# Two-layer trunk: attention, gated FFN, delta network, gated FFN, final norm

A Trainium2 kernel in Tile, and a series of changes to it. Each change is traced through the code, then its result is given.

`Trunk.run` executes attention, a gated FFN, a gated delta network and a second FFN, then a final norm. `dense` multiplies F32R high and low halves with three matmuls per tile, accumulating in PSUM `big` tiles of two banks or `bank` tiles of one. For the FFN, `UpProjection.tokens` scales the rows of `h` in place, part by part, and forms seven operands (`11`, `21`, `t1` to `t4`, `22`), while `start(2)` begins the products of the first two row blocks early. `UpProjection.run` combines seven half-size products per block, holding each `p25` tile until its `p2` and `p5` have been added. Tile inserts the semaphores, gives each tile a slot at its first write, and uses `ahead` only as a scheduling priority.

## The inputs

The reference program's inputs, by name, type and shape:

~~~text
x: float32 [1, 1024, 1024]
norm_mix: float32 [2, 1024]
norm_ffn: float32 [2, 1024]
norm_final: float32 [1024]
attn_w_in: float32 [1, 1024, 2560]
attn_q_norm: float32 [1, 128]
attn_k_norm: float32 [1, 128]
attn_w_out: float32 [1, 1024, 1024]
gdn_w_in: float32 [1, 1024, 6208]
gdn_conv_w: float32 [1, 5, 4096]
gdn_conv_b: float32 [1, 4096]
gdn_a_log: float32 [1, 2, 16]
gdn_dt_bias: float32 [1, 2, 16]
gdn_o_norm: float32 [1, 128]
gdn_w_out: float32 [1, 2048, 1024]
ffn_w_up: float32 [2, 1024, 5632]
ffn_conv_w: float32 [2, 3, 5632]
ffn_conv_b: float32 [2, 5632]
ffn_w_down: float32 [2, 2816, 1024]
~~~

## The kernel

This version passes the check below. Parts that the changes do not touch are left out, as marked.

~~~python
from contextlib import ExitStack, contextmanager
from functools import partial
import numpy as np
import concourse.bass as bass
import concourse.tile as tile
from concourse import mybir
from concourse.bass_utils import run_bass_kernel_spmd
F32 = mybir.dt.float32
F32R = mybir.dt.float32r
F16 = mybir.dt.float16
AF = mybir.ActivationFunctionType
ALU = mybir.AluOpType
AX = mybir.AxisListType
PSUM = bass.MemoryType.PSUM
DRAM = bass.MemoryType.DRAM
P = 128
S = 1024
D = 1024
KT = D // P
NC = S // P
NH = 8
EPS = 1e-6
NFF = 22
G_FIRST, G_MORE = 6, 21
LAG = 2
RAWS = 7
H2 = S // 2
HALVES = (slice(0, H2), slice(H2, S))
PARTS = (slice(0, H2), slice(H2, H2 + 2 * P), slice(H2 + 2 * P, S))
Q32 = [slice(32 * i, 32 * i + 32) for i in range(4)]
def flat(t):
    return t.rearrange("p a b -> p (a b)")
class Trunk:
    def __init__(self, ctx, tc, ap):
        self.tc, self.nc, self.ap = tc, tc.nc, ap
        nc = self.nc
        pool = lambda **k: ctx.enter_context(tc.tile_pool(reuse_waits="tile", **k))
# ... lines 38 to 43 left out
        self.ones = self.const.tile([P, 1], F32, name="ones")
        nc.vector.memset(self.ones, 1.0)
        self.ident = self.load("ident", [P, P])
        self.power = self.const.tile([P, 16], F32, name="power")
# ... lines 48 to 51 left out
    def load(self, name, shape, pool=None, src=None, bufs=None):
        t = (pool or self.const).tile(list(shape), F32, name=name, bufs=bufs)
        self.nc.sync.dma_start(out=t, in_=self.ap[name] if src is None else src)
        return t
    def base(self, i, dtype=F32R):
        return self.bp.tile([P, S], dtype, name=f"base{i}")
    def big(self):
        return self.mm.tile([P, S], F32, name="mm")
    def bank(self):
        return getattr(self, self.ring).tile([P, H2], F32, name=self.ring)
    @contextmanager
    def ahead(self, n):
        tc = self.tc
        p = tc.cur_priority
        q = tc.cur_priority = p - n * 100000
        yield
        tc.cur_priority = p + tc.cur_priority - q
    def banks(self, **bufs):
        ctx = ExitStack()
        for n, b in bufs.items():
            setattr(self, n, ctx.enter_context(self.tc.tile_pool(reuse_waits="tile", name=n, bufs=b, space=PSUM)))
        return ctx
    def spill(self, name, src, shape=(P, S)):
        t = self.dram.tile(list(shape), F32, name=name)
        self.nc.sync.dma_start(out=t, in_=src)
        return t
    def split(self, src, hi, lo, engine=None):
        self.nc.scalar.copy(out=hi, in_=src)
        (engine or self.nc.vector).tensor_tensor(out=lo, in0=src, in1=hi.bitcast(F32), op=ALU.subtract)
    def weights(self, src, raws=None):
        kt, n = src.shape[1], src.shape[2]
        step = H2 // n
        out = []
        for k in range(0, kt, step):
            c = min(step, kt - k)
            raw = (raws or self.wp).tile([P, H2], F32, name="w_raw", bufs=RAWS if raws else 2)[:, :c * n]
            hi, lo = (t[:, :c * n] for t in self.pair(self.wp, "w", H2))
            self.nc.sync.dma_start(out=raw, in_=src[:, k:k + c].rearrange("p k n -> p (k n)"))
            self.split(raw, hi, lo)
            out += [(hi[:, i * n:(i + 1) * n], lo[:, i * n:(i + 1) * n]) for i in range(c)]
        return out
    def dense(self, acc, w, ys, halves=HALVES, apart=False, first=True, last=True):
        if apart:
            for hs in halves:
                self.dense(acc[:, hs], w, ys, [hs])
            return
        n = len(ys)
        one = len(halves) == 1
        for k, ((hi, lo), (yh, yl)) in enumerate(zip(w, ys)):
            for t, (a, y) in enumerate(((hi, yh), (hi, yl), (lo, yh))):
                for hs in halves:
                    self.nc.tensor.matmul(acc if one else acc[:, hs], lhsT=a, rhs=y[:, hs],
                                          start=(first and k + t == 0), stop=(last and k == n - 1 and t == 2))
    def pair(self, pool, tag="y", w=S):
        return (pool.tile([P, w], F32R, name=tag + "h"), pool.tile([P, w], F32R, name=tag + "l"))
    def rstd(self, tot, n, pool, tag="rs"):
        nc = self.nc
        w = tot.shape[-1]
        v, r = (pool.tile([P, w], F32, name=f"{tag}{i}_{w}", bufs=2) for i in range(2))
        nc.vector.tensor_scalar(out=v, in0=tot, scalar1=1.0 / n, scalar2=EPS, op0=ALU.mult, op1=ALU.add)
        nc.gpsimd.tensor_tensor(out=r, in0=v, in1=self.power[:, :w], op=ALU.pow)
        return r
    def lane_sums(self, acc, sq):
        for j in range(sq.shape[-1] // P):
            self.nc.tensor.matmul(acc[:, j:j + 1], lhsT=sq[:, j * P:(j + 1) * P], rhs=self.ones,
                                  start=True, stop=True)
    def spread(self, r, bc=None):
        bc = self.bank() if bc is None else bc
        for j in range(r.shape[-1]):
            self.nc.tensor.matmul(bc[:, j * P:(j + 1) * P], lhsT=r[:, j:j + 1].to_broadcast([P, P]), rhs=self.ident,
                                  start=True, stop=True)
        return bc
    def squares(self, x, cs, k):
        nc = self.nc
        if k == 0:
            nc.scalar.activation(out=self.ssq[:, cs], in_=x, func=AF.Square)
        else:
            sq = self.sqp.tile([P, H2], F32, name="sq", bufs=2)[:, :cs.stop - cs.start]
            nc.scalar.activation(out=sq, in_=x, func=AF.Square)
            nc.vector.tensor_tensor(out=self.ssq[:, cs], in0=self.ssq[:, cs], in1=sq, op=ALU.add)
    def open_squares(self, pool):
        self.sqp = pool
        self.ssq = pool.tile([P, S], F32, name="ssq")
    def scales(self, cs, tot, bc):
        self.lane_sums(tot, self.ssq[:, cs])
        return self.spread(self.rstd(tot[:, 0:(cs.stop - cs.start) // P], D, self.sqp), bc)
    def scaled(self, y, x, gain, bc):
        self.nc.vector.scalar_tensor_tensor(out=y, in0=x, scalar=gain, in1=bc, op0=ALU.mult, op1=ALU.mult)
    def norm(self, h, gain, ys=None, out=None):
        nc = self.nc
        for i, hs in enumerate(HALVES):
            with self.ahead(1 - i):
                acc = self.big()
                bc = self.scales(hs, *(acc[:, b] for b in HALVES))
            for k in range(KT):
                y = self.sqp.tile([P, H2], F32, name="y", bufs=2)
                self.scaled(y, h[k][:, hs], gain[:, k:k + 1], bc)
                if out is not None:
                    out(k, i, y)
                else:
                    self.split(y, ys[k][0][:, hs], ys[k][1][:, hs], nc.gpsimd if k % 2 else nc.vector)
    def rope(self, acc, gain, swap_gain, sq, tmp):
        nc = self.nc
        raw = tmp.tile([P, S], F32, name="t")
        sw = tmp.tile([P, S], F32, name="t")
        nc.scalar.copy(out=raw, in_=acc)
        nc.scalar.activation(out=sq, in_=acc, func=AF.Square)
        for j in range(4):
            nc.sync.dma_start(out=sw[Q32[j]], in_=raw[Q32[j ^ 1]])
        nc.vector.scalar_tensor_tensor(out=raw, in0=raw, scalar=gain, in1=self.cos, op0=ALU.mult, op1=ALU.mult)
        nc.vector.scalar_tensor_tensor(out=sw, in0=sw, scalar=swap_gain, in1=self.sin, op0=ALU.mult, op1=ALU.mult)
        nc.vector.tensor_tensor(out=raw, in0=raw, in1=sw, op=ALU.add)
        return raw
    def attention(self):
        nc, tc, ap = self.nc, self.tc, self.ap
        w = ap["attn_in"]
        with ExitStack() as ctx, ExitStack() as right:
            kv = right.enter_context(tc.tile_pool(reuse_waits="tile", name="kv", bufs=1, side="right"))
            tmp = right.enter_context(tc.tile_pool(reuse_waits="tile", name="tmp", bufs=5, side="right"))
# ... lines 171 to 173 left out
            vh = kv.tile([P, NC, 256], F32R, name="vh")
            vl = kv.tile([P, NC, 256], F32R, name="vl")
            scale = kv.tile([P, NH, NC], F32, name="scale")
            qd, gd = [], []
            with tc.tile_pool(reuse_waits="tile", name="yp", bufs=KT) as yp, tc.tile_pool(reuse_waits="tile", name="rp", bufs=1) as rp:
                self.open_squares(rp)
                for i, hs in enumerate(HALVES):
                    for k in range(KT):
                        nc.sync.dma_start(out=o[k][:, hs], in_=ap["xT"][k][:, hs])
                        self.squares(o[k][:, hs], hs, k)
                self.cos = self.load("cos", [P, S], rp)
                self.sin = self.load("sin", [P, S], rp)
                ys = [self.pair(yp) for _ in range(KT)]
                self.norm(o, self.gain_mix[:, 0], ys)
                def proj(i, **how):
                    acc = self.big()
                    self.dense(acc, self.weights(w[i]), ys, **how)
                    return acc
                def keys(j, acc):
                    sq = tmp.tile([P, S], F32, name="t")
                    r = self.rope(acc, gains[:, 2:3], gains[:, 3:4], sq, tmp)
                    kp = self.pair(kv, f"k{j}")
                    tot = self.bank()
                    self.lane_sums(tot, sq)
                    rk = self.rstd(tot[:, :NC], P, tmp)
                    for i, hs in enumerate(HALVES):
                        bc = self.spread(rk[:, 4 * i:4 * i + 4])
                        nc.vector.tensor_tensor(out=r[:, hs], in0=r[:, hs], in1=bc, op=ALU.mult)
                    self.split(r, *kp)
                    ks.append(kp)
                def queries(h, acc):
                    sq = tmp.tile([P, S], F32, name="t")
                    r = self.rope(acc, gains[:, 0:1], gains[:, 1:2], sq, tmp)
                    tot = self.bank()
                    self.lane_sums(tot, sq)
                    nc.vector.tensor_scalar(out=scale[:, h], in0=self.rstd(tot[:, :NC], P, tmp),
                                            scalar1=float(P) ** -0.5, scalar2=None, op0=ALU.mult)
                    qd.append(self.spill(f"qd{h}", r))
                def gate(h, acc):
                    sg = tmp.tile([P, S], F32, name="t")
                    nc.scalar.activation(out=sg, in_=acc, func=AF.Sigmoid)
                    gd.append(self.spill(f"gd{h}", sg))
                acc = [proj(NH + j, apart=True) for j in range(2)]
                keys(0, acc[0])
                accs = [self.bank() for _ in range(4)]
                for k in range(0, KT, 2):
                    for (hi, lo), (yh, yl) in zip(self.weights(ap["attn_v"][:, k:k + 2]), ys[k:k + 2]):
                        for i in range(NC):
                            for n, (a, b) in enumerate(((yh, hi), (yl, hi), (yh, lo))):
                                nc.tensor.matmul(accs[i // 2][:, i % 2 * 256:(i % 2 + 1) * 256],
                                                 lhsT=a[:, i * P:(i + 1) * P], rhs=b, start=(yh is ys[0][0] and i % 2 + n == 0),
                                                 stop=(yh is ys[-1][0] and i % 2 == 1 and n == 2))
                for i in range(4):
                    self.split(accs[i], flat(vh[:, 2 * i:2 * i + 2]), flat(vl[:, 2 * i:2 * i + 2]))
                last = partial(keys, 1, acc[1])
                for h in range(NH):
# ... lines 230 to 239 left out
            olo = ctx.enter_context(tc.tile_pool(reuse_waits="tile", name="olo", bufs=1))
            with tc.tile_pool(reuse_waits="tile", name="qp", bufs=2) as qp, tc.tile_pool(reuse_waits="tile", name="pt", bufs=4) as ptp:
                ys = heads.run(olo, qp, ptp)
            right.close()
            self.out_proj(lambda m: ap["attn_out"][m], ys, lambda m: ap["xT"][m])
    def out_proj(self, w, ys, res):
        self.open_operands()
        self.open_h()
        with self.tc.tile_pool(reuse_waits="tile", name="ot", bufs=2) as ot:
            for i, cs in enumerate(PARTS):
                n = cs.stop - cs.start
                for m in range(KT):
                    acc = self.bank()[:, :n]
                    self.dense(acc, self.weights(w(m), ot), ys, [cs])
                    r = ot.tile([P, H2], F32, name="res")[:, :n]
                    self.nc.sync.dma_start(out=r, in_=res(m)[:, cs])
                    self.nc.vector.tensor_tensor(out=self.h[m][:, cs], in0=acc, in1=r, op=ALU.add)
                    self.squares(self.h[m][:, cs], cs, m)
    def open_operands(self):
        self.ops = ExitStack()
        pool = self.ops.enter_context(self.tc.tile_pool(reuse_waits="tile", name="ops", bufs=1, side="right"))
        self.b = {n: [self.pair(pool, f"{n}{k}", H2) for k in range(4)] for n in ("11", "21", "t1", "t2")}
    def ffn_layer(self, layer):
        nc, tc, ap = self.nc, self.tc, self.ap
        gd = [self.dram.tile([P, S], F32, name=f"g{layer}_{f}") for f in range(NFF)]
        xd = [self.dram.tile([P, S], F32, name=f"xf{layer}_{k}") for k in range(KT)]
# ... lines 266 to 268 left out
        with ExitStack() as ctx:
            gs = GatedRows(self, gd, ctx)
            with tc.tile_pool(reuse_waits="tile", name="us", bufs=1) as us:
# ... lines 272 to 274 left out
                with tc.tile_pool(reuse_waits="tile", name="up", bufs=2) as pool:
# ... lines 276 to 295 left out
    def gates(self, ys, dp, tmp):
        nc, ap = self.nc, self.ap
        rows = tmp.tile([P, S], F32, name="t")[:64]
# ... lines 299 to 310 left out
        tri = dp.tile([P, 4, P], F32, name="pr", bufs=6)[:, :2]
# ... lines 312 to 314 left out
        wide = dp.tile([P, 4, 2, P], F32, name="o", bufs=3)
# ... lines 316 to 320 left out
        work = lambda: dp.tile([P, 4, P], F32, name="w", bufs=6)
# ... lines 322 to 343 left out
        self.egc, self.negc, self.ebias, self.egl, self.yds = (
            dp.tile([P, 2, P], F32, name=n) for n in ("egc", "negc", "ebias", "egl", "yds"))
# ... lines 346 to 357 left out
        self.grow = self.dram.tile([2, P, P], F32, name="grow")
        for d in range(2):
            nc.sync.dma_start(out=self.grow[d], in_=rs[:, d])
    def conv5(self, acc, c, tmp):
        nc = self.nc
        t = tmp.tile([P, S], F32, name="t")
        nc.scalar.activation(out=t, in_=acc, func=AF.Identity, scale=c[:, 2:3], bias=c[:, 5:6])
        for i, sh in ((0, -2), (1, -1), (3, 1), (4, 2)):
            o, a = (t[:, -sh:], acc[:, :S + sh]) if sh < 0 else (t[:, :S - sh], acc[:, sh:])
            nc.vector.scalar_tensor_tensor(out=o, in0=a, scalar=c[:, i:i + 1], in1=o, op0=ALU.mult, op1=ALU.add)
        nc.scalar.activation(out=t, in_=t, func=AF.Silu)
        return t
    def gdn_in(self, j, ys, tmp, dp):
        nc = self.nc
        w, cw = self.ap["gdn_in"], self.cw5
        pk = self.dram.tile([NC, P, 5, P], F32, name=f"pk{j}")
        self.pk.append(pk)
        def proj(i):
            acc = self.big()
            self.dense(acc, self.weights(w[i]), ys, apart=(j == 0))
            return acc
        def put(i, t):
            nc.sync.dma_start(out=pk[:, :, i].rearrange("n p c -> p n c"), in_=t.rearrange("p (n c) -> p n c", n=NC))
        def natural(t, i):
            for h in range(2):
                pt = self.bank()
                for n in range(4):
                    nc.tensor.transpose(out=pt[:, n * P:(n + 1) * P], in_=t[:, h * H2 + n * P:h * H2 + (n + 1) * P],
                                        identity=self.ident)
                r = tmp.tile([P, H2], F32, name="h", bufs=2)
                nc.scalar.copy(out=r, in_=pt)
                nc.sync.dma_start(out=pk[4 * h:4 * h + 4, :, i].rearrange("n p c -> p n c"),
                                  in_=r.rearrange("p (n c) -> p n c", n=4))
        kq = [self.conv5(proj(c), cw[:, c], tmp) for c in (8 + j, j)]
        with self.ahead(2):
            tot = self.bank()
            for i in range(2):
                for h, hs in enumerate(HALVES):
                    sq = tmp.tile([P, H2], F32, name="h", bufs=2)
# ... lines 397 to 399 left out
            self.rq.append(dp.tile([P, NC, 2], F32, name="rq", bufs=2))
# ... lines 401 to 403 left out
            rd = self.dram.tile([NC, P], F32, name=f"rd{j}")
            nc.sync.dma_start(out=rd.rearrange("n p -> p n"), in_=r[:, :NC])
            for h, hs in enumerate(HALVES):
                bc = tmp.tile([P, H2], F32, name="h", bufs=2)
# ... lines 408 to 413 left out
            for i in (1, 0):
                kks[i], qks[i] = (dp.tile([P, H2], F32, name=n, bufs=3) for n in ("kks", "qks"))
# ... lines 416 to 434 left out
    def gate_rows(self, i, acc, tmp):
        z = tmp.tile([P, S], F32, name="t")
        self.nc.scalar.activation(out=z, in_=acc, func=AF.Silu)
        self.zd[i] = self.spill(f"zd{i}", z)
    def decay(self, j, d, kks, qks, dp):
        nc = self.nc
        ah, al, prs = {}, {}, {}
        for i in (range(4) if d == 0 else range(3, -1, -1)):
            if i // 2 not in ah:
                ah[i // 2], al[i // 2] = (dp.tile([P, 8, P], F16, name=n, bufs=3) for n in ("ah", "al"))
            pr = prs[i] = dp.tile([P, 4, P], F32, name="pr", bufs=6)
# ... lines 446 to 454 left out
            at = dp.tile([P, 4, P], F32, name="at", bufs=1)
# ... lines 456 to 461 left out
    def delta_buffers(self, dp):
        nc = self.nc
        self.zb = {n: dp.tile([P, 16, P], F16, name=n, bufs=1) for n in ("ax", "bx", "t0", "w0")}
# ... lines 465 to 472 left out
        for n, w in (("mask4", P), ("id32", 32), ("ident", P)):
            t = self.load(n, [P, w], dp) if n != "ident" else self.ident
            half[n] = dp.tile([P, w], F16, name=n + "_16", bufs=1)
            nc.vector.tensor_copy(out=half[n], in_=t)
        self.mask4, self.id32, self.ident16 = half["mask4"], half["id32"], half["ident"]
        self.nident16, self.twice16 = (dp.tile([P, P], F16, name=n, bufs=1) for n in ("nident16", "twice16"))
        for t, f in ((self.nident16, -1.0), (self.twice16, 2.0)):
            nc.vector.tensor_scalar(out=t, in0=self.ident, scalar1=f, scalar2=None, op0=ALU.mult)
    def inverse(self, d, ah, al, dp):
# ... lines 482 to 489 left out
        def plus(acc, l, r, base):
            for m in range(16):
                nc.tensor.matmul(acc[:, m], lhsT=l[:, m], rhs=r[:, m], start=(m == 0), stop=False)
            nc.tensor.matmul(flat(acc), lhsT=self.ident16, rhs=base, start=False, stop=True)
        packed = lambda: self.ip.tile([P, 16, 32], F32, name="ip")
        small = lambda n: dp.tile([P, 16, 32], F16, name=n, bufs=2 if n == "tp" else 1)
# ... lines 496 to 513 left out
        for lv in range(3):
            wk = dp.tile([P, 16, 32], F16, name="wk", bufs=1)
# ... lines 516 to 526 left out
        wk = dp.tile([P, 16, 32], F16, name="wk", bufs=1)
# ... lines 528 to 545 left out
        x64 = dp.tile([P, 16, 64], F16, name="x64", bufs=1)
        for h in range(2):
            ms = range(8 * h, 8 * h + 8)
            hs = slice(8 * h, 8 * h + 8)
            acc = self.ip.tile([P, 8, 64], F32, name="ip")
# ... lines 551 to 553 left out
            acc = self.ip.tile([P, 8, 64], F32, name="ip")
# ... lines 555 to 560 left out
        for h in (range(4) if d == 0 else range(3, -1, -1)):
            ms = range(4 * h, 4 * h + 4)
            hs = slice(4 * h, 4 * h + 4)
            acc = self.ip.tile([P, 4, P], F32, name="ip")
# ... lines 565 to 568 left out
            r = dp.tile([P, 4, P], F16, name="r", bufs=2)
            nc.scalar.copy(out=r, in_=acc)
            acc = self.ip.tile([P, 4, P], F32, name="ip")
# ... lines 572 to 574 left out
            ws[h] = dp.tile([P, 4, P], F32, name="w", bufs=6)
            nc.scalar.copy(out=ws[h], in_=acc)
        return ws
    def chain(self, j, d, ws, prs, o, dp):
        nc = self.nc
        st = dp.tile([P, 2, P], F32, name="st", bufs=1)
        sd = dp.tile([P, 2, P], F32, name="sd", bufs=1)
        for t in range(NC):
# ... lines 583 to 587 left out
            c = dp.tile([P, 5, P], F32, name="c", bufs=2)
            nc.sync.dma_start(out=c, in_=self.pk[j][n])
            kT, qT, kn, v = c[:, 0], c[:, 1], c[:, 2], c[:, 3:5]
            if t < NC - 1:
                kd = dp.tile([P, 2, P], F32, name="kd", bufs=1)
# ... lines 593 to 598 left out
            if t:
                a = self.cp.tile([P, 2, 2, P], F32, name="cp")
                nc.tensor.matmul(a[:, 0], lhsT=kT, rhs=flat(st), start=True, stop=True)
                nc.tensor.matmul(a[:, 1], lhsT=qT, rhs=flat(st), start=True, stop=True)
                r = dp.tile([P, 2, P], F32, name="r0", bufs=1)
# ... lines 604 to 614 left out
            b = self.cp.tile([P, 2, 2, P], F32, name="cp")
            for e in range(2):
                nc.tensor.matmul(b[:, 0, e], lhsT=w[:, i + e], rhs=r[:, e], start=True, stop=True)
            y = dp.tile([P, 2, P], F32, name="y", bufs=1)
            nc.scalar.copy(out=y, in_=b[:, 0])
            if t < NC - 1:
                cc = self.cp.tile([P, 2, P], F32, name="cp")
# ... lines 622 to 633 left out
    def head_out(self, j, o, dp):
        nc = self.nc
        od = [self.dram.tile([P, S], F32, name=f"od{2 * j + e}") for e in range(2)]
        for i in (1, 0):
            hs = HALVES[i]
            ss = dp.tile([P, 8], F32, name="ss", bufs=1)
            of = o[i].rearrange("p n e c -> p (n e) c")
            for m in range(8):
                sq = dp.tile([P, P], F32, name="sq", bufs=1)
# ... lines 643 to 651 left out
            for e in range(2):
                z = dp.tile([P, H2], F32, name="z", bufs=1)
# ... lines 654 to 660 left out
    def gdn(self):
        nc, tc, ap = self.nc, self.tc, self.ap
        self.pk, self.rq, self.zd, self.od = [], [], {}, []
        with ExitStack() as left, ExitStack() as right:
# ... lines 665 to 668 left out
            yp = yps.enter_context(tc.tile_pool(reuse_waits="tile", name="yp", bufs=KT))
# ... lines 670 to 674 left out
            dp = right.enter_context(tc.tile_pool(reuse_waits="tile", name="dp", bufs=1, side="right"))
            tmp = right.enter_context(tc.tile_pool(reuse_waits="tile", name="tmp", bufs=3, side="right"))
# ... lines 677 to 681 left out
            for j in range(8):
                if j < 7:
                    grams[j + 1] = self.gdn_in(j + 1, ys, tmp, dp)
                if j == 6:
                    yps.close()
                    oy = left.enter_context(tc.tile_pool(reuse_waits="tile", name="oy", bufs=KT // 2))
                o = [dp.tile([P, 4, 2, P], F32, name="o", bufs=3) for _ in range(2)]
                for d in range(2):
                    with self.ahead(4):
                        ah, al, prs = self.decay(j, d, *grams[j], dp)
                        ws = self.inverse(d, ah, al, dp)
                    with self.ahead(2):
                        self.chain(j, d, ws, prs, o, dp)
                self.head_out(j, o, dp)
            os = self.split_rows(self.od[:8], oy, tmp)
            for m in range(KT):
                acc = self.big()
                self.dense(acc, self.weights(ap["gdn_out"][m][:, :8]), os)
                r = tmp.tile([P, S], F32, name="t")
                nc.sync.dma_start(out=r, in_=xd[m])
                nc.vector.tensor_tensor(out=r, in0=acc, in1=r, op=ALU.add)
                xd[m] = self.spill(f"x{m}", r)
# ... lines 704 to 706 left out
            self.psum = self.banks(sp=4)
            self.out_proj(lambda m: ap["gdn_out"][m][:, 8:], os, lambda m: xd[m])
    def split_rows(self, rows, yp, tmp):
        out = []
        for i, r in enumerate(rows):
            t = tmp.tile([P, S], F32, name="t")
            self.nc.sync.dma_start(out=t, in_=r)
            out.append(self.pair(yp) if i >= KT // 2 else (self.base(2 * i), self.base(2 * i + 1)))
            self.split(t, *out[-1])
        return out
    def open_h(self):
        self.hp = ExitStack()
        hp = self.hp.enter_context(self.tc.tile_pool(reuse_waits="tile", name="hp", bufs=1, side="right"))
        self.h = [hp.tile([P, S], F32, name=f"h{k}") for k in range(KT)]
        self.open_squares(hp)
    def run(self, out, start, stop):
        nc, tc = self.nc, self.tc
        self.psum = self.banks(sp=4)
        if start > 0:
# ... lines 726 to 728 left out
            for k in range(KT):
                nc.sync.dma_start(out=self.h[k], in_=self.ap["xT"][k])
                for i, hs in enumerate(HALVES):
                    self.squares(self.h[k][:, hs], hs, k)
        stages = [self.attention, lambda: self.ffn_layer(0), self.gdn, lambda: self.ffn_layer(1)]
        for f in stages[start:stop]:
            f()
        if stop == 5:
            self.norm(self.h, self.gain_final,
                      out=lambda k, i, y: nc.sync.dma_start(out=out[k][:, HALVES[i]], in_=y))
        else:
            for k in range(KT):
                nc.sync.dma_start(out=out[k], in_=self.h[k])
        self.hp.close()
        self.psum.close()
class UpProjection:
    def __init__(self, trunk, layer, us, gp):
        self.t, self.nc, self.us, self.gp, self.b = trunk, trunk.nc, us, gp, trunk.b
        self.w = trunk.ap["ffn_up"][layer]
        for n, i in (("t4", 0), ("22", 4)):
            self.b[n] = [[t[:, hs] for hs in HALVES] for t in (trunk.base(i + k) for k in range(4))]
        self.b["t3"] = [trunk.pair(us, f"t3{k}", H2) for k in range(4)]
        self.cw = trunk.load("ffn_cw", [P, 2 * NFF, 4], us, trunk.ap["ffn_cw"][layer], bufs=1)
        self.started = []
    def src(self, f, r, k):
        return self.w[r * NFF + f][:, 4 * k:4 * k + 4]
    def tokens(self, gain):
        t, nc, h = self.t, self.nc, self.t.h
        engines = {"v": nc.vector, "p": nc.gpsimd}
        def sub(x, z, out, e="v"):
            engines[e].tensor_tensor(out=out, in0=x, in1=z, op=ALU.subtract)
        def put(name, k, xs, x, e):
            hi, lo = self.b[name][k]
            t.split(x, hi[:, xs], lo[:, xs], engines[e[k]])
        acc = t.big()
        with t.ahead(1):
            bc = t.scales(HALVES[0], *(acc[:, b] for b in HALVES))
        for k in range(KT):
            x = h[k][:, HALVES[0]]
            t.scaled(x, x, gain[:, k:k + 1], bc)
            put("11" if k < 4 else "21", k % 4, slice(0, H2), x, "vpvp")
        ys = []
        for cs in PARTS[1:]:
            xs = slice(cs.start - H2, cs.stop - H2)
            y = [[h[k][:, xs], h[k][:, cs]] for k in range(KT)]
            acc = t.bank() if ys else t.big()
            with t.ahead(2):
                bc = t.scales(cs, acc[:, :2 * P], acc[:, H2 - 2 * P:H2] if ys else acc[:, H2:H2 + 2 * P])
            for k in range(KT):
                t.scaled(y[k][1], y[k][1], gain[:, k:k + 1], bc)
            if not ys:
                self.start(2)
            for k in range(4):
                sub(y[k][1], y[k][0], y[k][0])
                put("t1", k, xs, y[k][0], "vpvp")
            for k in range(4):
                sub(y[k + 4][1], y[k][0], y[k][0])
                put("t2", k, xs, y[k][0], "vpvp")
            ys.append((xs, y))
        for xs, y in ys:
            for k in range(4):
                sub(y[k + 4][1], y[k][1], y[k][1])
                put("t3", k, xs, y[k][1], "pvpv")
            for k in range(4):
                sub(y[k + 4][0], y[k][0], y[k + 4][0], "vpvp"[k])
                put("t4", k, xs, y[k + 4][0], "vvvv")
                put("22", k, xs, y[k + 4][1], "pvpv")
    def start(self, n):
        for _ in range(n):
            p1, p25, ua = self.begin()
            for k, (acc, name) in enumerate(((p1, "11"), (p25[:, HALVES[0]], "21"))):
                self.t.dense(acc, self.t.weights(self.src(len(self.started), 0, k)), self.b[name], [slice(0, H2)])
            self.nc.scalar.copy(out=ua[:, HALVES[0]], in_=p1)
            self.started.append((p25, ua))
    def begin(self):
        return self.t.bank(), self.t.big(), self.us.tile([P, S], F32, name="ua", bufs=2)
    def operands(self, f):
        nc, raw = self.nc, []
        slot = lambda n: self.up.tile([P, H2], F32, name=n, bufs=2 if n[0] == "a" else 3)
        if f < 2:
            free = iter([self.gp.tile([P, H2], F32, name=n) for n in 3 * ("gh", "gl")])
            slot = lambda n, up=slot: next(free, None) or up(n)
        for r in range(2):
            for k in range(2):
                x = slot(f"a{r}{k}")
                nc.sync.dma_start(out=x, in_=self.src(f, r, k).rearrange("p k n -> p (k n)"))
                raw.append(x)
        a11, a12, a21, a22 = raw
        s = [slot("s") for _ in range(4)]
        for i, (x, z, op, e) in enumerate(((a21, a22, ALU.add, nc.gpsimd), (s[0], a11, ALU.subtract, nc.vector),
                                           (a11, a21, ALU.subtract, nc.gpsimd), (a12, s[1], ALU.subtract, nc.vector))):
            e.tensor_tensor(out=s[i], in0=x, in1=z, op=op)
        return {"p1": (a11, "11"), "p2": (a12, "21"), "p5": (s[0], "t1"), "p6": (s[1], "t2"), "p7": (s[2], "t3"),
                "p4": (a22, "t4"), "p3": (s[3], "22")}
    def product(self, acc, ops, name):
        x, col = ops[name]
        hi, lo = self.t.pair(self.t.wp, "w", H2)
        self.t.split(x, hi, lo, self.nc.gpsimd if name in ("p6", "p4") else self.nc.vector)
        w = [(hi[:, k * P:(k + 1) * P], lo[:, k * P:(k + 1) * P]) for k in range(4)]
        self.t.dense(acc, w, self.b[col], [slice(0, H2)])
        return acc
    def run(self, up, gs):
        t, nc = self.t, self.nc
        self.up, cw = up, self.cw
        def add(out, x, acc):
            nc.vector.tensor_tensor(out=out, in0=acc, in1=x, op=ALU.add)
        for f in range(NFF):
            early = f < len(self.started)
            with t.ahead(early):
                ops = self.operands(f)
            if early:
                p25, ua = self.started[f]
            else:
                p1, p25, ua = self.begin()
                nc.scalar.copy(out=ua[:, HALVES[0]], in_=self.product(p1, ops, "p1"))
                self.product(p25[:, HALVES[0]], ops, "p2")
            p2, p5 = (p25[:, hs] for hs in HALVES)
            ub = up.tile([P, S], F32, name="ub", bufs=2)
            u2 = self.us.tile([P, H2], F32, name="u2", bufs=1)
            (ua0, ua1), (ub0, ub1) = ([u[:, hs] for hs in HALVES] for u in (ua, ub))
            with t.ahead(early):
                self.product(p5, ops, "p5")
                p6 = self.product(t.bank(), ops, "p6")
            add(u2, ua0, p6)
            add(ua0, ua0, p2)
            add(ua1, u2, p5)
            add(ub1, u2, self.product(t.bank(), ops, "p7"))
            add(ub0, ub1, self.product(t.bank(), ops, "p4"))
            add(ub1, ub1, p5)
            add(ua1, ua1, self.product(t.bank(), ops, "p3"))
            ts = []
            for u, i in ((ua, f), (ub, NFF + f)):
                c = up.tile([P, S], F32, name="t", bufs=2)
# ... lines 862 to 864 left out
                nc.vector.scalar_tensor_tensor(out=c[:, :S - 1], in0=u[:, 1:], scalar=cw[:, i, 2:3],
                                               in1=c[:, :S - 1], op0=ALU.mult, op1=ALU.add)
                ts.append(c)
            nc.scalar.activation(out=ts[0], in_=ts[0], func=AF.Silu)
            nc.vector.tensor_tensor(out=ts[0], in0=ts[0], in1=ts[1], op=ALU.mult)
# ... lines 870 to 872 left out
class GatedRows:
    def __init__(self, trunk, gd, ctx):
        self.t, self.gd, self.ctx = trunk, gd, ctx
        self.gp = ctx.enter_context(trunk.tc.tile_pool(reuse_waits="tile", name="gp", bufs=G_FIRST))
        self.rp = ctx.enter_context(trunk.tc.tile_pool(reuse_waits="tile", name="rp", bufs=2))
    def prefetch(self):
        self.ready = [self.get(f, 0, self.gp) for f in range(G_FIRST)]
    def raw(self):
        return self.rp.tile([P, H2], F32, name="raw")
    def get(self, f, i, pool):
        r = self.raw()
        self.t.nc.sync.dma_start(out=r, in_=self.gd[f][:, HALVES[i]])
        p = self.t.pair(pool, "g", H2)
        self.t.split(r, *p)
        return p
    def more(self):
        self.gm = self.ctx.enter_context(self.t.tc.tile_pool(reuse_waits="tile", name="gm", bufs=G_MORE))
    def half(self, i):
        pools = [self.gp] * G_FIRST + [self.gm] * (NFF - G_FIRST)
        out = self.ready if i == 0 else []
        return out + [self.get(f, i, pools[f]) for f in range(len(out), NFF)]
class Halved:
    def __init__(self, *tiles):
        self.tiles = tiles
    def __getitem__(self, idx):
        i = idx[1].start // H2
        return self.tiles[i][:, idx[1].start - i * H2:idx[1].stop - i * H2]
class Heads:
    def __init__(self, trunk, qd, gd, ks, vh, vl, scale, tmp):
        self.t, self.nc = trunk, trunk.nc
        self.qd, self.gd, self.ks, self.vh, self.vl, self.scale, self.tmp = qd, gd, ks, vh, vl, scale, tmp
        self.groups = [(h, i) for h in range(NH) for i in range(2)]
        self.qs, self.sgs, self.ps, self.accs, self.waiting, self.ys = {}, {}, {0: []}, {}, [], []
    def queries(self, g, pair):
        h, half = self.groups[g]
        q = self.tmp.tile([P, S], F32, name="t")[:, :H2]
        self.nc.sync.dma_start(out=q, in_=self.qd[h][:, HALVES[half]])
        self.qs[g] = pair
        self.t.split(q, *pair)
    def gate(self, g):
        h, half = self.groups[g]
        self.sgs[g] = self.tmp.tile([P, H2], F32, name="sg", bufs=3)
        self.nc.sync.dma_start(out=self.sgs[g], in_=self.gd[h][:, HALVES[half]])
    def first(self):
        self.queries(0, [self.t.base(k)[:, :H2] for k in (2, 3)])
        for i in range(4):
            self.scores(0, self.t.base(4 + i, F32))
    def scores(self, g, p):
# ... lines 921 to 932 left out
        m = self.tmp.tile([P, 4], F32, name="m", bufs=14)
# ... lines 934 to 940 left out
    def weigh(self):
# ... lines 942 to 949 left out
        if j == NC - 1:
            hs = HALVES[half]
            hi, lo = (y[:, hs] for y in self.ys[h])
            og = self.tmp.tile([P, S], F32, name="t")[:, :H2]
            nc.vector.tensor_tensor(out=og, in0=self.accs.pop(g), in1=self.sgs.pop(g), op=ALU.mult)
            self.t.split(og, hi, lo)
    def run(self, olo, qp, ptp):
        nc, t = self.nc, self.t
        self.ys = [(t.base(h), olo.tile([P, S], F32R, name=f"ol{h}")) for h in range(NH)]
        self.gate(0)
        for g, (h, half) in enumerate(self.groups):
# ... lines 961 to 964 left out
            for j in range(NC):
                if g + 1 < len(self.groups) and j % 2 == 0:
                    self.scores(g + 1, qp.tile([P, S], F32, name="p", bufs=8))
                pt = t.bank()
                for i in range(4):
                    nc.tensor.transpose(out=pt[:, i * P:(i + 1) * P], in_=self.ps[g][i][:, j * P:(j + 1) * P],
                                        identity=t.ident)
                self.waiting.append((g, j, t.pair(ptp, "p", H2)))
                t.split(pt, *self.waiting[-1][2])
                if len(self.waiting) > LAG:
                    self.weigh()
# ... lines 976 to 979 left out
def tiles(w, kt):
    k, n = w.shape
    return np.ascontiguousarray(w.reshape(k // P, P, n // P, P).transpose(2, 1, 0, 3))
def lanes(v):
    v = v.reshape(v.shape[:-1] + (-1, P))
    return np.ascontiguousarray(np.moveaxis(v, -1, 0))
# ... lines 986 to 1025 left out
    def lower(b):
        return ((row // b) % 2 == 1) & (row // b == col // b + 1)
    def upper(b):
        return ((row // b) % 2 == 0) & (row // b == col // b - 1)
# ... lines 1030 to 1032 left out
def rope_tables():
    f = np.float32
    inv = f(10000.0) ** (-(np.arange(32, dtype=f) * f(2.0) / f(64)))
    row = np.repeat(np.arange(16), 64).astype(f)
    col = np.tile(np.arange(64), 16).astype(f)
    ang = np.concatenate([inv[:, None] * row, inv[:, None] * col]).astype(f)
    c, s = np.cos(ang), np.sin(ang)
    cos = np.concatenate([c[:32], c[:32], c[32:], c[32:]])
    sin = np.concatenate([-s[:32], s[:32], -s[32:], s[32:]])
    return cos.astype(f), sin.astype(f)
def build(nc, arrs, start=0, stop=5):
    ap = {n: nc.dram_tensor(f"in_{n}_dram", v.shape, mybir.dt.from_np(v.dtype), kind="ExternalInput").ap()
          for n, v in arrs.items()}
    out = nc.dram_tensor("out_0_dram", (KT, P, S), F32, kind="ExternalOutput").ap()
    with tile.TileContext(nc) as tc, ExitStack() as ctx:
        Trunk(ctx, tc, ap).run(out, start, stop)
def kernel(**inputs):
    import concourse.bacc as bacc
    arrs = arrays({n: np.asarray(v) for n, v in inputs.items()})
    nc = bacc.Bacc("TRN2", target_bir_lowering=False, num_devices=1)
    build(nc, arrs)
    r = run_bass_kernel_spmd(nc, [{f"in_{n}_dram": v for n, v in arrs.items()}], core_ids=[0])
    got = r.results[0]["out_0_dram"]
    return np.ascontiguousarray(got.reshape(D, S).T).reshape(1, S, D)
~~~

## The check

Each version is built for the chip and then run in the instruction-level simulator with its race detector on. The run must end, and the outputs must be finite and agree with the reference within bounds. A version can fail by a data race (a PSUM bank conflict among them), a semaphore race, a deadlock, NaN or inf, wrong values, a read of memory that it has not written, or a refusal by the build. The simulator fills memory that was never written with NaN and refuses most reads of bytes that still belong to an earlier tile. Tile gives a tile its slot at its first write; tiles of one tag take their slots in the order in which the code first writes them, while other ready work may be reordered; a deadlock over slots is found when the kernel is built.

## Change 1, to the kernel above

~~~diff
--- before.py
+++ after.py
@@ -782,9 +782,9 @@
                 sub(y[k][1], y[k][0], y[k][0])
                 put("t1", k, xs, y[k][0], "vpvp")
             for k in range(4):
+                t.scaled(y[k + 4][1], y[k + 4][1], gain[:, k + 4:k + 5], bc)
                 sub(y[k + 4][1], y[k][0], y[k][0])
                 put("t2", k, xs, y[k][0], "vpvp")
-            ys.append((xs, y))
         for xs, y in ys:
             for k in range(4):
                 sub(y[k + 4][1], y[k][1], y[k][1])
~~~

The change has the `t2` loop in `tokens` call `t.scaled` on `y[k + 4][1]` ahead of its subtraction and removes the line `ys.append((xs, y))`. Two things are to be checked: whether rows 4 to 7 of each part of `h` are multiplied by `gain` and `bc` exactly once, and whether `t3`, `t4` and `22` are fully written before `product` reads them.

In each part, `for k in range(KT):` still calls `t.scaled` on rows 0 to 7, and the new line in the `t2` loop multiplies rows 4 to 7 in place again. Those rows carry `gain` and `bc` twice.

With the append gone `ys` stays empty, so `for xs, y in ys:` makes zero trips and its `put` calls for `t3`, `t4` and `22` never execute. The double scaling concerns values; a slot deadlock is found earlier, when the kernel is built.

An empty `ys` also makes `acc = t.bank() if ys else t.big()` take a `big` in the second part. The Trainium skill's PSUM page gives eight 2 KiB banks; `self.banks(sp=4)` takes four and a `big` needs two, so `mm` has at most two slots. First writes run: first-half `acc`, first-part `acc`, two `p25`, second-part `acc`, then two more `p25`, as `if not ys:` calls `self.start(2)` again. Each `p25` is held until `add(ub1, ub1, p5)`; `p5` reads 512 columns of `t1`; columns 256 to 511 need rows scaled from the second-part `acc`. That `acc` needs a `p25` slot, closing the circle.

Verdict: it deadlocks.

Result: the version deadlocked.

~~~text
DeadlockException: Deadlock detected!
Tile mm_5936 (needed by I-5937, InstMatmult from kernel.py::116) is waiting for a slot of tag 'mm' (without tag= or offset=, a tile's tag is its name) of pool 'mm' (bufs=2); all of that tag's slots are held by mm_5829, mm_5869.
Tile ua_5955 (needed by I-5992, InstTensorCopy from kernel.py::801) is waiting for a slot of tag 'ua' (without tag= or offset=, a tile's tag is its name) of pool 'us' (bufs=2); all of that tag's slots are held by ua_5830, ua_5870.
Tile w_raw_9543 (needed by I-9546, InstDMACopy from kernel.py::89) is waiting for a slot of tag 'w_raw' (without tag= or offset=, a tile's tag is its name) of pool 'wp' (bufs=2); all of that tag's slots are held by w_raw_9507, w_raw_9513.
[cut]
~~~

## Change 2, to the kernel above

~~~diff
--- before.py
+++ after.py
@@ -767,18 +767,18 @@
             x = h[k][:, HALVES[0]]
             t.scaled(x, x, gain[:, k:k + 1], bc)
             put("11" if k < 4 else "21", k % 4, slice(0, H2), x, "vpvp")
+        accs = t.big(), t.bank()
+        with t.ahead(1):
+            self.start(2)
         ys = []
-        for cs in PARTS[1:]:
+        for cs, acc in zip(PARTS[1:], accs):
             xs = slice(cs.start - H2, cs.stop - H2)
             y = [[h[k][:, xs], h[k][:, cs]] for k in range(KT)]
-            acc = t.bank() if ys else t.big()
             with t.ahead(2):
                 bc = t.scales(cs, acc[:, :2 * P], acc[:, H2 - 2 * P:H2] if ys else acc[:, H2:H2 + 2 * P])
-            for k in range(KT):
+            ys.append((xs, y))
+            for k in range(4):
                 t.scaled(y[k][1], y[k][1], gain[:, k:k + 1], bc)
-            if not ys:
-                self.start(2)
-            for k in range(4):
                 sub(y[k][1], y[k][0], y[k][0])
                 put("t1", k, xs, y[k][0], "vpvp")
             for k in range(4):
~~~

The change takes both `accs` and calls `self.start(2)` before the loop over parts, adds a second, earlier append to `ys`, and merges scaling into the `t1` loop over `range(4)`. Two things are to be checked: whether `accs[0]` can get its `mm` slot alongside the two `p25` tiles, and whether `y[k + 4][1]` is scaled before the `t2`, `t3` and `22` steps read it.

`accs = t.big(), t.bank()` only names the tiles; a slot comes at the first write. `accs[0]` is first written by `lane_sums` inside `t.scales`, in the loop, after `self.start(2)` has written two `p25` tiles. `ahead` shifts priority but not the order within one tag, so `mm` is first written as: first-half `acc`, `p25`, `p25`, `accs[0]`. A `big` is 4 KiB, two banks. PSUM has eight banks (the Trainium skill's PSUM page) and `self.banks(sp=4)` takes four, leaving two `mm` slots at most.

Once the first-half `acc` is read out, the two `p25` tiles own both slots. In `run`, each stays live until `add(ub1, ub1, p5)`. That `p5` is a product over all 512 columns of `t1`, and columns 0 to 255 come from rows scaled by the `bc` in `accs[0]`. So `accs[0]` waits for a `p25`, the `p25` for `p5`, `p5` for `t1`, and `t1` for `accs[0]`.

A second fault lies at `y[k + 4][1]`: scaling now covers `range(4)` only, so rows 4 to 7 enter `t2` unscaled. The old append also remains after the `t2` loop, so each part enters `ys` twice. The build meets the deadlock before any value exists.

Verdict: it deadlocks.

Result: the version deadlocked.

~~~text
DeadlockException: Deadlock detected!
Tile w_raw_9647 (needed by I-9650, InstDMACopy from kernel.py::89) is waiting for a slot of tag 'w_raw' (without tag= or offset=, a tile's tag is its name) of pool 'wp' (bufs=2); all of that tag's slots are held by w_raw_9611, w_raw_9617.
Tile mm_5811 (needed by I-5893, InstMatmult from kernel.py::116) is waiting for a slot of tag 'mm' (without tag= or offset=, a tile's tag is its name) of pool 'mm' (bufs=2); all of that tag's slots are held by mm_5814, mm_5854.
If the tiles on a line above must be live at the same time, raise bufs= for their tag or give some of them another tag.
  line 1053, in kernel: build(nc, arrs)
  line 1047, in build: with tile.TileContext(nc) as tc, ExitStack() as ctx:
~~~

## Change 3, to the kernel above

~~~diff
--- before.py
+++ after.py
@@ -754,45 +754,49 @@
         return self.w[r * NFF + f][:, 4 * k:4 * k + 4]
     def tokens(self, gain):
         t, nc, h = self.t, self.nc, self.t.h
-        engines = {"v": nc.vector, "p": nc.gpsimd}
-        def sub(x, z, out, e="v"):
-            engines[e].tensor_tensor(out=out, in0=x, in1=z, op=ALU.subtract)
-        def put(name, k, xs, x, e):
+        n = [0]
+        def engine():
+            n[0] += 1
+            return nc.vector if n[0] % 3 else nc.gpsimd
+        def sub(x, z, out):
+            engine().tensor_tensor(out=out, in0=x, in1=z, op=ALU.subtract)
+        def put(name, k, xs, x):
             hi, lo = self.b[name][k]
-            t.split(x, hi[:, xs], lo[:, xs], engines[e[k]])
-        acc = t.big()
+            t.split(x, hi[:, xs], lo[:, xs], engine())
         with t.ahead(1):
+            acc = t.big()
             bc = t.scales(HALVES[0], *(acc[:, b] for b in HALVES))
         for k in range(KT):
             x = h[k][:, HALVES[0]]
             t.scaled(x, x, gain[:, k:k + 1], bc)
-            put("11" if k < 4 else "21", k % 4, slice(0, H2), x, "vpvp")
+            put("11" if k < 4 else "21", k % 4, slice(0, H2), x)
         ys = []
-        for cs in PARTS[1:]:
+        for part, cs in enumerate(PARTS[1:]):
             xs = slice(cs.start - H2, cs.stop - H2)
             y = [[h[k][:, xs], h[k][:, cs]] for k in range(KT)]
-            acc = t.bank() if ys else t.big()
+            ys.append((xs, y))
+            acc = t.bank() if part else t.big()
             with t.ahead(2):
-                bc = t.scales(cs, acc[:, :2 * P], acc[:, H2 - 2 * P:H2] if ys else acc[:, H2:H2 + 2 * P])
-            for k in range(KT):
+                bc = t.scales(cs, acc[:, :2 * P], acc[:, H2 - 2 * P:H2] if part else acc[:, H2:H2 + 2 * P])
+            if part == 1:
+                with t.ahead(1):
+                    self.start(2)
+            for k in range(4):
                 t.scaled(y[k][1], y[k][1], gain[:, k:k + 1], bc)
-            if not ys:
-                self.start(2)
+                sub(y[k][1], y[k][0], y[k][0])
+                put("t1", k, xs, y[k][0])
             for k in range(4):
-                sub(y[k][1], y[k][0], y[k][0])
-                put("t1", k, xs, y[k][0], "vpvp")
-            for k in range(4):
+                t.scaled(y[k + 4][1], y[k + 4][1], gain[:, k + 4:k + 5], bc)
                 sub(y[k + 4][1], y[k][0], y[k][0])
-                put("t2", k, xs, y[k][0], "vpvp")
-            ys.append((xs, y))
+                put("t2", k, xs, y[k][0])
         for xs, y in ys:
             for k in range(4):
                 sub(y[k + 4][1], y[k][1], y[k][1])
-                put("t3", k, xs, y[k][1], "pvpv")
+                put("t3", k, xs, y[k][1])
             for k in range(4):
-                sub(y[k + 4][0], y[k][0], y[k + 4][0], "vpvp"[k])
-                put("t4", k, xs, y[k + 4][0], "vvvv")
-                put("22", k, xs, y[k + 4][1], "pvpv")
+                sub(y[k + 4][0], y[k][0], y[k + 4][0])
+                put("t4", k, xs, y[k + 4][0])
+                put("22", k, xs, y[k + 4][1])
     def start(self, n):
         for _ in range(n):
             p1, p25, ua = self.begin()
~~~

The change picks engines in `tokens` by a rotating counter, merges scaling into the `t1` and `t2` loops, and moves `self.start(2)` to the second part. Two things are to be checked: whether every operand that `engine()` may hand to `nc.gpsimd` lies in SBUF, and whether the `mm` slot behind the first part's `bc` can be released for the two `p25` tiles.

`engine()` serves `sub` and the subtraction in `split`. `sub` works on slices of `h`, whose pool `hp` is opened without `space=`, so in SBUF. `put` adds `hi` and `lo` from `self.b`, which `product` feeds to matmul as `rhs`; the Trainium skill's PSUM page says TensorE cannot read PSUM, so these too are SBUF. The PSUM operand `bc` goes only to `t.scaled`, which names `nc.vector`. Every third call on `nc.gpsimd` is therefore legal.

`self.banks(sp=4)` leaves four of eight PSUM banks, at most two `mm` slots of two banks each. First writes run: first-half `acc`, first-part `acc`, `p25`, `p25`. The first `acc` frees after eight `t.scaled` reads, the second after eight more: four in the `t1` loop, four in the `t2` loop, each ahead of its subtraction. Those reads need `h`, `gain` and `bc`, and no `p25`.

The second part's `bc` sits in a `bank`. With two `p1` tiles that is three of four `sp` slots, so `t1` completes while both `p25` tiles are held, and `p5` can run. The adds before `add(ub1, ub1, p5)` also need `t2`, `t3` and `t4`, which take no `mm` slot, so both `p25` are released.

Verdict: it passes the check.

Result: the version passed the check.

## Change 4, to the kernel above

~~~diff
--- before.py
+++ after.py
@@ -767,24 +767,24 @@
             x = h[k][:, HALVES[0]]
             t.scaled(x, x, gain[:, k:k + 1], bc)
             put("11" if k < 4 else "21", k % 4, slice(0, H2), x, "vpvp")
+        accs = t.big(), t.bank()
+        with t.ahead(1):
+            self.start(2)
         ys = []
-        for cs in PARTS[1:]:
+        for cs, acc in zip(PARTS[1:], accs):
             xs = slice(cs.start - H2, cs.stop - H2)
             y = [[h[k][:, xs], h[k][:, cs]] for k in range(KT)]
-            acc = t.bank() if ys else t.big()
             with t.ahead(2):
                 bc = t.scales(cs, acc[:, :2 * P], acc[:, H2 - 2 * P:H2] if ys else acc[:, H2:H2 + 2 * P])
-            for k in range(KT):
+            ys.append((xs, y))
+            for k in range(4):
                 t.scaled(y[k][1], y[k][1], gain[:, k:k + 1], bc)
-            if not ys:
-                self.start(2)
-            for k in range(4):
                 sub(y[k][1], y[k][0], y[k][0])
                 put("t1", k, xs, y[k][0], "vpvp")
             for k in range(4):
+                t.scaled(y[k + 4][1], y[k + 4][1], gain[:, k + 4:k + 5], bc)
                 sub(y[k + 4][1], y[k][0], y[k][0])
                 put("t2", k, xs, y[k][0], "vpvp")
-            ys.append((xs, y))
         for xs, y in ys:
             for k in range(4):
                 sub(y[k + 4][1], y[k][1], y[k][1])
~~~

The change takes both `accs` and calls `self.start(2)` before the loop over parts, appends to `ys` earlier, and scales rows inside the `t1` and `t2` loops. Two things are to be checked: whether each `y[k + 4][1]` is scaled exactly once before its first subtraction, and whether `accs[0]` can get an `mm` slot while both `p25` tiles are live.

In each part the `t1` loop scales `y[k][1]` for k = 0 to 3, and the `t2` loop scales `y[k + 4][1]` with `gain[:, k + 4:k + 5]` on the line before `sub(y[k + 4][1], y[k][0], y[k][0])`. Eight rows, one multiplication each, every one ahead of its first subtraction. This place holds.

The tile `accs[0]` is named before `self.start(2)` but first written by `lane_sums` within the loop's `t.scales`. Slots follow first writes, so tag `mm` goes: first-half `acc`, `p25`, `p25`, `accs[0]`. PSUM has eight 2 KiB banks; `self.banks(sp=4)` uses four, and each `[P, S]` F32 tile needs two, so at most two `mm` tiles fit.

After the first-half `acc` is freed, both slots belong to `p25` tiles. `run` keeps them until `add(ub1, ub1, p5)`, and `product(p5, ops, "p5")` reads `t1` over `slice(0, H2)`. Columns 0 to 255 of `t1` come from `put("t1", ...)` on rows scaled with the `bc` held in `accs[0]`. Thus `accs[0]` needs a `p25` released, that needs `p5`, `p5` needs `t1`, and `t1` needs `accs[0]`: two slots, three tiles, no exit.

Verdict: it deadlocks.

Result: the version deadlocked.

~~~text
DeadlockException: Deadlock detected!
Tile w_raw_9591 (needed by I-9594, InstDMACopy from kernel.py::89) is waiting for a slot of tag 'w_raw' (without tag= or offset=, a tile's tag is its name) of pool 'wp' (bufs=2); all of that tag's slots are held by w_raw_9555, w_raw_9561.
Tile mm_5811 (needed by I-5893, InstMatmult from kernel.py::116) is waiting for a slot of tag 'mm' (without tag= or offset=, a tile's tag is its name) of pool 'mm' (bufs=2); all of that tag's slots are held by mm_5814, mm_5854.
If the tiles on a line above must be live at the same time, raise bufs= for their tag or give some of them another tag.
  line 1053, in kernel: build(nc, arrs)
  line 1047, in build: with tile.TileContext(nc) as tc, ExitStack() as ctx:
~~~
